# A change to a kernel

A Trainium2 kernel in Tile. Each change is traced through the code before it is run; then its result is given, and at the end why.

## The reference

~~~python
import jax, jax.numpy as jnp
from jax import lax
import numpy as np
D_MODEL = 1024
BATCH = 1
SEQ = 512
DEPTH = 2
N_META = 16
N_A_LAYERS = DEPTH // 2
N_B_LAYERS = DEPTH - N_A_LAYERS
POOL_WINDOWS = (2, 4, 8, 16)
POOL_GROUP = D_MODEL // len(POOL_WINDOWS)
SB_HEADS = 16
SB_HEAD_DIM = D_MODEL // SB_HEADS
Q_BLOCK = 128
PEER_HEADS = 8
PEER_N_KEYS = 128
PEER_N_EXPERTS = PEER_N_KEYS * PEER_N_KEYS
PEER_TOPK = 16
PEER_QUERY_DIM = 256
PEER_HALF = PEER_QUERY_DIM // 2
PEER_CHUNK = 16
EPS = 1e-6
kernel_name = "yoco_pool_stickbreak_peer"
def rmsnorm(x, g):
    xf = x.astype(jnp.float32)
    y = xf * lax.rsqrt(jnp.mean(xf * xf, axis=-1, keepdims=True) + EPS)
    return (y * g.astype(jnp.float32)).astype(x.dtype)
def pool_mixer(h, w_pool, scale):
    L = h.shape[1]
    hf = h.astype(jnp.float32)
    pos = jnp.arange(L)
    outs = []
    for g, w in enumerate(POOL_WINDOWS):
        hg = hf[..., g * POOL_GROUP:(g + 1) * POOL_GROUP]
        c = jnp.cumsum(hg, axis=1)
        c_prev = jnp.pad(c, ((0, 0), (w, 0), (0, 0)))[:, :L]
        cnt = jnp.minimum(pos + 1, w).astype(jnp.float32)[None, :, None]
        pooled = ((c - c_prev) / cnt - hg).astype(h.dtype)
        outs.append(jnp.einsum('bsc,cd->bsd', pooled, w_pool[g]))
    return jnp.concatenate(outs, axis=-1) * scale
def stick_breaking(q, k, v):
    B, L, H, dh = q.shape
    pad = (-L) % Q_BLOCK
    Lp = L + pad
    nblk = Lp // Q_BLOCK
    pw = ((0, 0), (pad, 0), (0, 0), (0, 0))
    qb = jnp.pad(q, pw).reshape(B, nblk, Q_BLOCK, H, dh).transpose(1, 0, 3, 2, 4)
    kp = jnp.pad(k, pw).transpose(0, 2, 1, 3)
    vp = jnp.pad(v, pw).transpose(0, 2, 1, 3)
    key_pos = jnp.arange(Lp)
    key_real = key_pos >= pad
    scale = SB_HEAD_DIM ** -0.5
    def block(args):
        q_blk, i = args
        q_pos = i * Q_BLOCK + jnp.arange(Q_BLOCK)
        z = jnp.einsum('bhqd,bhkd->bhqk', q_blk, kp,
                       preferred_element_type=jnp.float32) * scale
        valid = (key_pos[None, :] < q_pos[:, None]) & key_real[None, :]
        log_keep = jnp.where(valid, jax.nn.log_sigmoid(-z), 0.0)
        after = lax.cumsum(log_keep, axis=3, reverse=True) - log_keep
        log_w = jax.nn.log_sigmoid(z) + after
        wgt = jnp.where(valid, jnp.exp(log_w), 0.0)
        return jnp.einsum('bhqk,bhkd->bqhd', wgt.astype(v.dtype), vp)
    out = lax.map(block, (qb, jnp.arange(nblk)))
    out = out.transpose(1, 0, 2, 3, 4).reshape(B, Lp, H * dh)
    return out[:, pad:]
def peer(h, w_query, sub_keys, u, v):
    B, L, D = h.shape
    nchunk = L // PEER_CHUNK
    hc = h.reshape(B, nchunk, PEER_CHUNK, D).transpose(1, 0, 2, 3)
    def chunk(hx):
        q = jnp.einsum('btd,dq->btq', hx, w_query).reshape(
            B, PEER_CHUNK, PEER_HEADS, 2, PEER_HALF)
        s = jnp.einsum('bthpc,hpnc->bthpn', q, sub_keys,
                       preferred_element_type=jnp.float32)
        top_s, top_i = lax.top_k(s, PEER_TOPK)
        cand_s = (top_s[..., 0, :, None] + top_s[..., 1, None, :]).reshape(
            B, PEER_CHUNK, PEER_HEADS, PEER_TOPK * PEER_TOPK)
        cand_i = (top_i[..., 0, :, None] * PEER_N_KEYS + top_i[..., 1, None, :]).reshape(
            B, PEER_CHUNK, PEER_HEADS, PEER_TOPK * PEER_TOPK)
        best_s, best_pos = lax.top_k(cand_s, PEER_TOPK)
        expert = jnp.take_along_axis(cand_i, best_pos, axis=-1)
        gate = jax.nn.softmax(best_s, axis=-1)
        u_sel = jnp.take(u, expert, axis=0)
        v_sel = jnp.take(v, expert, axis=0)
        act = jax.nn.gelu(jnp.einsum('btd,bthkd->bthk', hx, u_sel,
                                     preferred_element_type=jnp.float32), approximate=False)
        return jnp.einsum('bthk,bthkd->btd', (gate * act).astype(h.dtype), v_sel)
    y = lax.map(chunk, hc)
    return y.transpose(1, 0, 2, 3).reshape(B, L, D)
def setup_inputs(seed: int = 0) -> dict:
    key = jax.random.key(seed)
    ks = jax.random.split(key, 16)
    f = jnp.float32
    D = D_MODEL
    nrm = lambda k, shape, s: jax.random.normal(k, shape, f) * s
    return {
        "x": jax.random.normal(ks[0], (BATCH, SEQ, D), f),
        "meta_tokens": nrm(ks[1], (N_META, D), 1.0),
        "norm_mix": 1.0 + nrm(ks[2], (DEPTH, D), 0.02),
        "norm_ffn": 1.0 + nrm(ks[3], (DEPTH, D), 0.02),
        "pool_w": nrm(ks[4], (N_A_LAYERS, len(POOL_WINDOWS), POOL_GROUP, POOL_GROUP), POOL_GROUP ** -0.5),
        "pool_scale": 0.5 + nrm(ks[5], (N_A_LAYERS, D), 0.05),
        "kv_norm": 1.0 + nrm(ks[6], (D,), 0.02),
        "w_kv": nrm(ks[7], (D, 2 * D), D ** -0.5),
        "k_norm": 1.0 + nrm(ks[8], (SB_HEAD_DIM,), 0.02),
        "w_q": nrm(ks[9], (N_B_LAYERS, D, D), D ** -0.5),
        "q_norm": 1.0 + nrm(ks[10], (N_B_LAYERS, SB_HEAD_DIM), 0.02),
        "w_o": nrm(ks[11], (N_B_LAYERS, D, D), D ** -0.5),
        "peer_wq": nrm(ks[12], (DEPTH, D, PEER_HEADS * PEER_QUERY_DIM), D ** -0.5),
        "peer_keys": nrm(ks[13], (DEPTH, PEER_HEADS, 2, PEER_N_KEYS, PEER_HALF), PEER_HALF ** -0.5),
        "peer_u": nrm(ks[14], (DEPTH, PEER_N_EXPERTS, D), D ** -0.5),
        "peer_v": nrm(ks[15], (DEPTH, PEER_N_EXPERTS, D), 0.25),
    }
def reference(x, meta_tokens, norm_mix, norm_ffn, pool_w, pool_scale, kv_norm, w_kv, k_norm,
              w_q, q_norm, w_o, peer_wq, peer_keys, peer_u, peer_v):
    B = x.shape[0]
    meta = jnp.broadcast_to(meta_tokens[None].astype(x.dtype), (B, N_META, D_MODEL))
    h = jnp.concatenate([meta, x], axis=1)
    L = h.shape[1]
    k_sh = None
    v_sh = None
    for layer in range(DEPTH):
        hn = rmsnorm(h, norm_mix[layer])
        if layer < N_A_LAYERS:
            mix = pool_mixer(hn, pool_w[layer], pool_scale[layer])
        else:
            j = layer - N_A_LAYERS
            q = jnp.einsum('bld,de->ble', hn, w_q[j]).reshape(B, L, SB_HEADS, SB_HEAD_DIM)
            q = rmsnorm(q, q_norm[j])
            mix = jnp.einsum('ble,ed->bld', stick_breaking(q, k_sh, v_sh), w_o[j])
        h = h + mix
        h = h + peer(rmsnorm(h, norm_ffn[layer]), peer_wq[layer], peer_keys[layer],
                     peer_u[layer], peer_v[layer])
        if layer == N_A_LAYERS - 1:
            kv = jnp.einsum('bld,de->ble', rmsnorm(h, kv_norm), w_kv)
            k_sh = rmsnorm(kv[..., :D_MODEL].reshape(B, L, SB_HEADS, SB_HEAD_DIM), k_norm)
            v_sh = kv[..., D_MODEL:].reshape(B, L, SB_HEADS, SB_HEAD_DIM)
    return h[:, N_META:]
_drawn_inputs = setup_inputs
def setup_inputs(seed=0):
    import zlib
    import numpy as np
    out = dict(_drawn_inputs(seed))
    spreads = {}
    factors = {'norm_mix': 2.785, 'kv_norm': 3.449, 'k_norm': 6.424, 'q_norm': 6.15}
    for name, (base, spread) in spreads.items():
        noise = np.random.default_rng([zlib.crc32(name.encode()), seed]).standard_normal(out[name].shape)
        drawn = base * np.exp(spread * noise) if base else spread * noise
        out[name] = __import__('jax').numpy.asarray(drawn.astype(out[name].dtype))
    for name, factor in factors.items():
        out[name] = (out[name] * factor).astype(out[name].dtype)
    return out
~~~

## The kernel

This version passes the check below. Parts that the changes do not touch are left out, as marked.

~~~python
from contextlib import ExitStack
import concourse.bass as bass
import concourse.tile as tile
from concourse import mybir
from concourse._compat import with_exitstack
from concourse.masks import make_identity
F32 = mybir.dt.float32
F32R = mybir.dt.float32r
F16 = mybir.dt.float16
BF = mybir.dt.bfloat16
I32 = mybir.dt.int32
U32 = mybir.dt.uint32
AF = mybir.ActivationFunctionType
ALU = mybir.AluOpType
AX = mybir.AxisListType
PSUM = bass.MemoryType.PSUM
DRAM = bass.MemoryType.DRAM
P = 128
D = 1024
KC = D // P
S = 512
NT = S // P
NM = 16
H = 8
# ... lines 25 to 27 left out
AH = 16
DH = 64
EPS = 1e-6
LOWEST = -3.0e38
GSCALE = 32768.0
# ... lines 33 to 41 left out
@with_exitstack
def trunk_kernel(ctx: ExitStack, tc: tile.TileContext, x, meta, norm_mix, norm_ffn, pool_w, pool_scale,
                 kv_norm, w_kv, k_norm, w_q, q_norm, w_o, peer_wq, peer_keys, peer_ut, peer_uv, out):
    nc = tc.nc
    v, sc, pe, gp, sy = nc.vector, nc.scalar, nc.tensor, nc.gpsimd, nc.sync
    cp = ctx.enter_context(tc.tile_pool(name="cp", bufs=1))
    dram = ctx.enter_context(tc.tile_pool(name="dram", bufs=1, space=DRAM))
    def const(shape, dt, name):
        return cp.tile(shape, dt, name=name)
    ident = const([P, P], F32, "ident")
    make_identity(nc, ident)
    iota_f = const([P, P], F32, "iota_f")
    gp.iota(iota_f, pattern=[[1, P]], base=0, channel_multiplier=0, allow_small_or_imprecise_dtypes=True)
    iota_x = const([P, P, TG], F16, "iota_x")
    v.tensor_copy(iota_x, iota_f.unsqueeze(2).to_broadcast([P, P, TG]))
    iota_b = const([P, TK], BF, "iota_b")
    v.tensor_copy(iota_b, iota_f[:, :TK])
    mhalf = const([P, 8], F32, "mhalf")
    gp.memset(mhalf, -0.5)
    hx = [const([P, D], F32, f"hx{i}") for i in range(NT)]
    hm = const([P, D], F32, "hm")
    for i in range(NT):
        sy.dma_start(hx[i], x[0, i * P:(i + 1) * P, :])
    sy.dma_start(hm, meta)
    def bcast_row(pool, row, name, **kw):
        n = row.shape[-1]
# ... lines 68 to 95 stand in the diff
                kk = 4 * b + k
                pe.transpose(pt[:, k, :], xn[:, kk * P:(kk + 1) * P], ident)
            hs = hi[:, 4 * b:4 * b + 4, i * P:(i + 1) * P]
            sc.activation(hs, pt, AF.Copy)
            v.tensor_sub(lo[:, 4 * b:4 * b + 4, i * P:(i + 1) * P], pt, hs.bitcast(F32))
    def transposed_meta(psp, xn, dst):
        pt = psp.tile([P, 4, P], F32, name="pt", bufs=2)
        pm = pt.rearrange("p a b -> p (a b)")[:, :KC * NM].rearrange("p (k t) -> p k t", k=KC)
        for k in range(KC):
            pe.transpose(pm[:, k, :], xn[:NM, k * P:(k + 1) * P], ident[:NM, :NM])
        v.tensor_copy(dst, pm)
    def mm3(ps, whi, wlo, xhi, xlo, kc):
        for k in range(kc):
            pe.matmul(ps, whi(k), xhi(k), start=k == 0, stop=False)
            pe.matmul(ps, whi(k), xlo(k), start=False, stop=False)
# ... lines 111 to 177 stand in the diff
        nd = len(dense)
        c0 = len(gathered) * P
        ND = nd * P
        NB = ND // TB
        gout = dram.tile([P, NB, NK, TB], F32, name=f"gout{layer}")
        aout = [dram.tile([P, ND], F32, name=f"aout{layer}_{j}") for j in range(NK)]
        with ExitStack() as cl:
            kp = cl.enter_context(tc.tile_pool(name="kp", bufs=1))
            hn_nat = {}
            hi = kp.tile([P, KC, S], F32R, name="hn_hi")
            lo = kp.tile([P, KC, S], F32R, name="hn_lo")
            xtm = kp.tile([P, KC, NM], F32, name="hn_m") if with_meta else None
            keep = set(gathered) | ({NT} if with_meta else set())
# ... lines 191 to 208 stand in the diff
            psu = cl.enter_context(tc.tile_pool(name="psu", bufs=2, space=PSUM))
            gr = cl.enter_context(tc.tile_pool(name="gr", bufs=1))
            paced, vmark, amark, pmark = [], [], [], []
            def load_w(src):
                w = up.tile([P, KC, P], F32, name="w32", bufs=W32)
                sy.dma_start(w, src)
                whi = up.tile([P, KC, P], F32R, name="w_hi", bufs=2)
                wlo = up.tile([P, KC, P], F32R, name="w_lo", bufs=2)
                amark.append(sc.activation(whi, w, AF.Copy))
                paced.append(gp.tensor_sub(wlo, w, whi.bitcast(F32)))
                return w, whi, wlo
            def u_step(j, spill):
                w, whi, wlo = load_w(peer_ut[layer, j])
                ps = psu.tile([P, S], F32, name="psu")
                pmark.append(mm3(ps[:, :ND], lambda k: whi[:, k, :], lambda k: wlo[:, k, :],
                                 lambda k: hi[:, k, c0:], lambda k: lo[:, k, c0:], KC))
                ac = up.tile([P, ND], F32, name="ac", bufs=4)
                sc.activation(ac, ps[:, :ND], AF.Gelu)
                if spill:
                    sc.dma_start(aout[j], ac)
                return ac
            def gather_rows(i, h, i1, i2, gate, ns, acc, first):
                ef = gr.tile([P, TK], F32, name="ef", bufs=2)
                v.tensor_scalar(ef, i1, float(NK), float(layer * NE), ALU.mult, ALU.add)
                ei = gr.tile([P, TK], I32, name=f"ei{i}_{h}")
                v.tensor_add(ei, ef, i2)
                def fetch(s0):
                    pair = []
                    for q in range(2):
                        row = gr.tile([P, 2 * D], F32, name="row", bufs=4)
# ... lines 239 to 244 left out
                def dot(pair):
                    dots = gr.tile([P, 2], F32, name="dots", bufs=2)
                    for q in range(2):
                        prod = gr.tile([P, D], BF, name="prod")
                        with tc.issue_after(vmark[-1].ins):
                            v.scalar_tensor_tensor(prod, pair[q][:, :D], 1.0, hn_nat[i], ALU.mult, ALU.mult,
                                                   accum_out=dots[:, q:q + 1])
# ... lines 252 to 279 left out
            with ExitStack() as c1:
                tp = c1.enter_context(tc.tile_pool(name="tp", bufs=1))
                ps1 = c1.enter_context(tc.tile_pool(name="ps1", bufs=2, space=PSUM))
# ... lines 283 to 361 left out
                with tc.tile_pool(name="qp", bufs=1) as qp:
# ... lines 363 to 375 left out
                            qt = qp.tile([P, S], F32, name="qt", bufs=3)
# ... lines 377 to 415 left out
                def build_gates(n, i1, i2, gate):
# ... lines 417 to 444 left out
                    for t0 in range(0, P, TG):
# ... lines 446 to 453 left out
                        waiting.append((t0, ab))
# ... lines 455 to 483 left out
            with tc.tile_pool(name="vp", bufs=2) as vp, tc.tile_pool(name="psv", bufs=1, space=PSUM) as psv:
# ... lines 485 to 498 left out
                def v_step(j):
# ... lines 500 to 518 left out
                    whi = vp.tile([P, ND], F32R, name="wt_hi")
                    wlo = vp.tile([P, ND], F32R, name="wt_lo")
                    sc.activation(whi, wt, AF.Copy)
                    vmark.append(v.tensor_sub(wlo, wt, whi.bitcast(F32)))
                    for n in range(nd):
                        ts = slice(n * P, (n + 1) * P)
                        for wp, vq, st, en in ((whi, vhi, j == vs[0], False), (whi, vlo, False, False),
                                               (wlo, vhi, False, j == vs[-1])):
                            for half in range(2):
                                pe.matmul(y[n][half], wp[:, ts], vq[:, half * 512:(half + 1) * 512],
# ... lines 529 to 532 left out
                    else:
                        v_step(j)
                    tu += ucost
                    while tr < tu and row_step():
                        tr += ROW_PERIOD[1] / 4
                while row_step():
                    pass
                for n, i in enumerate(dense):
                    for half in range(2):
                        cs = slice(half * 512, (half + 1) * 512)
                        v.tensor_add(hx[i][:, cs], hx[i][:, cs], y[n][half])
            if with_meta:
                rp = cl.enter_context(tc.tile_pool(name="rp", bufs=1))
                rps = cl.enter_context(tc.tile_pool(name="rps", bufs=1, space=PSUM))
                pi = rp.tile([P, 1], I32, name="pi")
                gp.iota(pi, pattern=[[0, 1]], base=0, channel_multiplier=1)
                pj = rp.tile([P, 1], I32, name="pj")
                v.tensor_scalar(pj, pi, NM - 1, None, ALU.bitwise_and)
                pf = rp.tile([P, 1], F32, name="pf")
                v.tensor_copy(pf, pj)
                rr = rp.tile([P, H, NM], F32, name="rr")
                v.tensor_scalar(rr, iota_f[:, :NM].unsqueeze(1).to_broadcast([P, H, NM]), pf, None,
                                ALU.is_equal)
                for half in range(2):
                    cs = slice(half * 512, (half + 1) * 512)
# ... lines 558 to 605 stand in the diff
            gq = kvp.tile([P, 1], F32, name="gq")
            for t, src in ((gk, k_norm), (gq, q_norm[0])):
                for half in range(2):
# ... lines 609 to 716 stand in the diff
    peer(0, True)
    attention()
    peer(1, False)
    for i in range(NT):
        sy.dma_start(out[0, i * P:(i + 1) * P, :], hx[i])
def kernel(x, meta_tokens, norm_mix, norm_ffn, pool_w, pool_scale, kv_norm, w_kv, k_norm,
           w_q, q_norm, w_o, peer_wq, peer_keys, peer_u, peer_v):
    import numpy as np
    import concourse.bacc as bacc
    from concourse.bass_utils import run_bass_kernel_spmd
    ins = dict(
        x=x,
        meta=np.tile(meta_tokens, (H, 1)),
        norm_mix=norm_mix, norm_ffn=norm_ffn, pool_w=pool_w, pool_scale=pool_scale,
        kv_norm=kv_norm, w_kv=w_kv, k_norm=k_norm, w_q=w_q, q_norm=q_norm, w_o=w_o,
        peer_wq=np.asarray(peer_wq).reshape(2, KC, P, 2 * H, P).transpose(0, 3, 2, 1, 4),
        peer_keys=np.asarray(peer_keys).reshape(2, 2 * H, NK, P).transpose(0, 3, 1, 2),
        peer_ut=np.asarray(peer_u).reshape(2, NK, NK, KC, P).transpose(0, 1, 4, 3, 2),
        peer_uv=np.concatenate([peer_u, peer_v], axis=2).reshape(2 * NE, 2 * D),
    )
    nc = bacc.Bacc("TRN2", target_bir_lowering=False, num_devices=1)
    arrays, args = {}, []
    for name, a in ins.items():
        a = np.ascontiguousarray(a)
        arrays[f"in_{name}_dram"] = a
        args.append(nc.dram_tensor(f"in_{name}_dram", a.shape, mybir.dt.from_np(a.dtype),
                                   kind="ExternalInput").ap())
    out = nc.dram_tensor("out_0_dram", (1, S, D), F32, kind="ExternalOutput").ap()
# ... lines 745 to 748 left out
~~~

## The check

Each version is built for the chip and then run in the instruction-level simulator with its race detector on. The run must end, and the outputs must be finite and agree with the reference within bounds. A version can fail by a data race, a semaphore race, a deadlock, NaN or inf, wrong values, a read of memory that it has not written, or a refusal by the build. The simulator fills memory that was never written with NaN and refuses most reads of bytes that still belong to an earlier tile. Tile gives a tile its slot at its first write; tiles of one tag take their slots in the order in which the code first writes them, while other ready work may be reordered; a deadlock over slots is found when the kernel is built.

## Change 1, to the kernel above

~~~diff
--- before.py
+++ after.py
@@ -68,28 +68,15 @@
         t = pool.tile([P, n], F32, name=name, **kw)
         sy.dma_start(t, bass.AP(tensor=row.tensor, offset=row.offset, ap=[[0, P], [1, n]]))
         return t
-    def rstd_of(pool, tiles):
-        ss = pool.tile([P, 8], F32, name="ss")
+    def rstd_of(pool, t):
         junk = pool.tile([P, D], BF, name="junk")
-        for i, t in enumerate(tiles):
-            sc.activation(junk, t, AF.Square, accum_out=ss[:, i:i + 1])
-        n = len(tiles)
-        va = pool.tile([P, 8], F32, name="va")
-        gp.tensor_scalar(va[:, :n], ss[:, :n], 1.0 / D, EPS, ALU.mult, ALU.add)
-        r = pool.tile([P, 8], F32, name="rstd")
-        gp.tensor_tensor(r[:, :n], va[:, :n], mhalf[:, :n], ALU.pow)
+        ss = pool.tile([P, 2], F32, name="ss")
+        sc.activation(junk, t, AF.Square, accum_out=ss[:, 0:1])
+        gp.tensor_scalar(ss[:, 1:2], ss[:, 0:1], 1.0 / D, EPS, ALU.mult, ALU.add)
+        r = pool.tile([P, 1], F32, name="rstd")
+        gp.tensor_tensor(r, ss[:, 1:2], mhalf[:, :1], ALU.pow)
         return r
-    def normed(pool, t, r, i, g, **kw):
-        o = pool.tile([P, D], F32, name="xn", **kw)
-        v.scalar_tensor_tensor(o, t, r[:, i:i + 1], g, ALU.mult, ALU.mult)
-        return o
-    def split(pool, src, shape, name, lo_eng=None, bufs=None):
-        hi = pool.tile(shape, F32R, name=name + "_hi", bufs=bufs)
-        lo = pool.tile(shape, F32R, name=name + "_lo", bufs=bufs)
-        sc.activation(hi, src, AF.Copy)
-        (lo_eng or v).tensor_sub(lo, src, hi.bitcast(F32))
-        return hi, lo
-    def transposed_split(pool, psp, xn, hi, lo, i):
+    def transposed_split(psp, xn, hi, lo, i):
         for b in range(2):
             pt = psp.tile([P, 4, P], F32, name="pt", bufs=2)
             for k in range(4):
@@ -111,67 +98,74 @@
             last = pe.matmul(ps, wlo(k), xhi(k), start=False, stop=k == kc - 1)
         return last
     def pool_mixer():
-        with tc.tile_pool(name="pm", bufs=1) as sp, tc.tile_pool(name="pmps", bufs=2, space=PSUM) as psp:
-            g = bcast_row(sp, norm_mix[0], "gmix")
-            scale = bcast_row(sp, pool_scale[0], "pscale")
-            pw = sp.tile([P, 4, 2, 256], F32, name="pw")
+        with tc.tile_pool(name="pm", bufs=1) as s1, tc.tile_pool(name="pm2", bufs=2) as sp, \
+                tc.tile_pool(name="pmps", bufs=2, space=PSUM) as psp:
+            g = bcast_row(s1, norm_mix[0], "gmix")
+            scale = bcast_row(s1, pool_scale[0], "pscale")
+            pw = s1.tile([P, 4, 2, 256], F32, name="pw")
             sy.dma_start(pw, pool_w[0].rearrange("g (c p) d -> p g c d", p=P))
             L = S + NM
-            xt = sp.tile([P, KC, L], F32, name="xt")
-            tiles = hx + [hm]
-            r = rstd_of(sp, tiles)
-            for i in range(NT):
-                xn = normed(sp, hx[i], r, i, g, bufs=2)
+            rc = s1.tile([P, 4, NM], F32, name="rc")
+            for gi in range(4):
+                w = 2 << gi
+                for t in range(w):
+                    gp.memset(rc[:, gi, t:t + 1], 1.0 / min(t + 1, w))
+            sums = [s1.tile([P, KC, L], F32, name=f"sum{gi}") for gi in range(5)]
+            pooled = s1.tile([P, KC, L], F32, name="pooled")
+            rep = s1.tile([P, KC, H, NM], F32, name="rep")
+            def normed_t(t, n, cols):
+                r = rstd_of(sp, t)
+                xn = sp.tile([P, D], F32, name="xn")
+                v.scalar_tensor_tensor(xn, t, r, g, ALU.mult, ALU.mult)
                 for b in range(2):
                     pt = psp.tile([P, 4, P], F32, name="pt")
                     for k in range(4):
                         kk = 4 * b + k
-                        pe.transpose(pt[:, k, :], xn[:, kk * P:(kk + 1) * P], ident)
-                    sc.activation(xt[:, 4 * b:4 * b + 4, NM + i * P:NM + (i + 1) * P], pt, AF.Copy)
-            xnm = normed(sp, hm, r, NT, g, bufs=2)
-            transposed_meta(psp, xnm, xt[:, :, :NM])
-            rc = sp.tile([P, 4, NM], F32, name="rc")
-            for gi in range(4):
-                w = 2 << gi
-                for t in range(w):
-                    gp.memset(rc[:, gi, t:t + 1], 1.0 / min(t + 1, w))
-            src = xt
-            bufs2 = [sp.tile([P, KC, L], F32, name="wa"), sp.tile([P, KC, L], F32, name="wb")]
-            pt_ = sp.tile([P, KC, L], F32, name="pooled")
-            for gi in range(4):
-                w = 2 << gi
-                h = w // 2
-                dst = bufs2[gi % 2]
-                k0 = 2 * gi
-                v.tensor_copy(dst[:, k0:, :h], src[:, k0:, :h])
-                v.tensor_add(dst[:, k0:, h:], src[:, k0:, h:], src[:, k0:, :L - h])
-                ks = slice(k0, k0 + 2)
-                t0 = sp.tile([P, 2, NM], F32, name="t0")
-                v.tensor_tensor(t0[:, :, :w], dst[:, ks, :w],
-                                rc[:, gi, :w].unsqueeze(1).to_broadcast([P, 2, w]), ALU.mult)
-                v.tensor_sub(pt_[:, ks, :w], t0[:, :, :w], xt[:, ks, :w])
-                v.scalar_tensor_tensor(pt_[:, ks, w:], dst[:, ks, w:], 1.0 / w, xt[:, ks, w:],
-                                       ALU.mult, ALU.subtract)
-                src = dst
-            pm_rep = sp.tile([P, KC, H, NM], F32, name="pmrep")
-            v.tensor_copy(pm_rep, pt_[:, :, :NM].unsqueeze(2).to_broadcast([P, KC, H, NM]))
-            for i in range(NT + 1):
+                        pe.transpose(pt[:, k, :n], xn[:n, kk * P:(kk + 1) * P], ident[:n, :n])
+                    sc.activation(sums[0][:, 4 * b:4 * b + 4, cols], pt[:, :, :n], AF.Copy)
+            def pool_cols(a, b):
+                for gi in range(4):
+                    w = 2 << gi
+                    h = w // 2
+                    src, dst = sums[gi], sums[gi + 1]
+                    k0 = 2 * gi
+                    ks = slice(k0, k0 + 2)
+                    if a == 0:
+                        v.tensor_copy(dst[:, k0:, :h], src[:, k0:, :h])
+                        v.tensor_add(dst[:, k0:, h:b], src[:, k0:, h:b], src[:, k0:, :b - h])
+                        t0 = sp.tile([P, 2, NM], F32, name="t0")
+                        v.tensor_tensor(t0[:, :, :w], dst[:, ks, :w],
+                                        rc[:, gi, :w].unsqueeze(1).to_broadcast([P, 2, w]), ALU.mult)
+                        v.tensor_sub(pooled[:, ks, :w], t0[:, :, :w], sums[0][:, ks, :w])
+                        if b > w:
+                            v.scalar_tensor_tensor(pooled[:, ks, w:b], dst[:, ks, w:b], 1.0 / w,
+                                                   sums[0][:, ks, w:b], ALU.mult, ALU.subtract)
+                    else:
+                        v.tensor_add(dst[:, k0:, a:b], src[:, k0:, a:b], src[:, k0:, a - h:b - h])
+                        v.scalar_tensor_tensor(pooled[:, ks, a:b], dst[:, ks, a:b], 1.0 / w,
+                                               sums[0][:, ks, a:b], ALU.mult, ALU.subtract)
+            def mix(t, lhsT):
                 for half in range(2):
                     ps = psp.tile([P, 512], F32, name="pmix")
                     for gg in range(2):
                         gi = 2 * half + gg
                         for c in range(2):
-                            if i < NT:
-                                lhsT = pt_[:, 2 * gi + c, NM + i * P:NM + (i + 1) * P]
-                            else:
-                                lhsT = pm_rep[:, 2 * gi + c].rearrange("p g t -> p (g t)")
-                            pe.matmul(ps[:, gg * 256:(gg + 1) * 256], lhsT, pw[:, gi, c, :],
+                            pe.matmul(ps[:, gg * 256:(gg + 1) * 256], lhsT(2 * gi + c), pw[:, gi, c, :],
                                       start=c == 0, stop=c == 1)
                     cs = slice(half * 512, (half + 1) * 512)
-                    mx = sp.tile([P, 512], F32, name="mx", bufs=2)
+                    mx = sp.tile([P, 512], F32, name="mx")
                     v.tensor_mul(mx, ps, scale[:, cs])
-                    t = hx[i] if i < NT else hm
                     gp.tensor_add(t[:, cs], t[:, cs], mx)
+            normed_t(hm, NM, slice(0, NM))
+            pool_cols(0, NM)
+            v.tensor_copy(rep, pooled[:, :, :NM].unsqueeze(2).to_broadcast([P, KC, H, NM]))
+            for i in range(NT):
+                cols = slice(NM + i * P, NM + (i + 1) * P)
+                normed_t(hx[i], P, cols)
+                pool_cols(cols.start, cols.stop)
+                mix(hx[i], lambda k: pooled[:, k, cols])
+                if i == 0:
+                    mix(hm, lambda k: rep[:, k].rearrange("p g t -> p (g t)"))
     def peer(layer, with_meta):
         gathered = list(GATHERED)
         dense = [i for i in range(NT) if i not in gathered]
@@ -191,18 +185,18 @@
             for i in keep:
                 hn_nat[i] = kp.tile([P, D], F32, name=f"hnat{i}")
             ym = kp.tile([P, D], F32, name="ym") if with_meta else None
-            with tc.tile_pool(name="pn", bufs=1) as sp, tc.tile_pool(name="pnps", bufs=2, space=PSUM) as psp:
-                g = bcast_row(sp, norm_ffn[layer], "gffn")
+            with tc.tile_pool(name="pn", bufs=2) as sp, tc.tile_pool(name="pnps", bufs=2, space=PSUM) as psp:
+                g = bcast_row(sp, norm_ffn[layer], "gffn", bufs=1)
                 tiles = hx + ([hm] if with_meta else [])
-                r = rstd_of(sp, tiles)
                 for i, t in enumerate(tiles):
+                    r = rstd_of(sp, t)
                     if i in keep:
                         xn = hn_nat[i]
                     else:
                         xn = sp.tile([P, D], F32, name="xn", bufs=2)
-                    v.scalar_tensor_tensor(xn, t, r[:, i:i + 1], g, ALU.mult, ALU.mult)
+                    v.scalar_tensor_tensor(xn, t, r, g, ALU.mult, ALU.mult)
                     if i < NT:
-                        transposed_split(sp, psp, xn, hi, lo, i)
+                        transposed_split(psp, xn, hi, lo, i)
                     else:
                         transposed_meta(psp, xn, xtm)
             up = cl.enter_context(tc.tile_pool(name="up", bufs=1))
@@ -558,48 +552,14 @@
                     ps = rps.tile([P, 512], F32, name=f"rps{half}")
                     pe.matmul(ps, rr.rearrange("p g t -> p (g t)"), ym[:, cs], start=True, stop=True)
                     v.tensor_add(hm[:, cs], hm[:, cs], ps)
-    def norm_transposed(sp, psp, gain, hi, lo, metas=None):
-        g = bcast_row(sp, gain, "gkv", bufs=2)
-        tiles = hx + ([hm] if metas is not None else [])
-        r = rstd_of(sp, tiles)
-        for i, t in enumerate(tiles):
-            xn = normed(sp, t, r, i, g, bufs=2)
-            if i < NT:
-                transposed_split(sp, psp, xn, hi, lo, i)
-            else:
-                pt = psp.tile([P, 4, P], F32, name="pt", bufs=2)
-                pm = pt.rearrange("p a b -> p (a b)")[:, :KC * NM].rearrange("p (k t) -> p k t", k=KC)
-                for k in range(KC):
-                    pe.transpose(pm[:, k, :], xn[:NM, k * P:(k + 1) * P], ident[:NM, :NM])
-                sc.activation(metas[0], pm, AF.Copy)
-                v.tensor_sub(metas[1], pm, metas[0].bitcast(F32))
-    def load_half(sp, src):
-        w = sp.tile([P, KC, 512], F32, name="wn32", bufs=2)
-        sy.dma_start(w, src.rearrange("(k p) n -> p k n", p=P))
-        whi = sp.tile([P, KC, 512], F32R, name="wn_hi", bufs=1)
-        wlo = sp.tile([P, KC, 512], F32R, name="wn_lo", bufs=1)
-        sc.activation(whi, w, AF.Copy)
-        v.tensor_sub(wlo, w, whi.bitcast(F32))
-        return whi, wlo
-    def head_normed(sp, psp, ps, n, dstT, half, gcol, cols):
-        sq = sp.tile([P, 512], F32, name="sq", bufs=2)
-        sc.activation(sq[:n], ps[:n], AF.Square)
-        ss = sp.tile([P, 8], F32, name="hss", bufs=2)
-        v.tensor_reduce(ss[:n], sq[:n].rearrange("p (h c) -> p h c", c=DH), AX.X, ALU.add)
-        gp.tensor_scalar(ss[:n], ss[:n], 1.0 / DH, EPS, ALU.mult, ALU.add)
-        rs = sp.tile([P, 8], F32, name="hrs", bufs=2)
-        gp.tensor_tensor(rs[:n], ss[:n], mhalf[:n], ALU.pow)
-        kn = sp.tile([P, 512], F32, name="kn", bufs=2)
-        v.tensor_tensor(kn[:n].rearrange("p (h c) -> p h c", c=DH), ps[:n].rearrange("p (h c) -> p h c", c=DH),
-                        rs[:n].unsqueeze(2).to_broadcast([n, 8, DH]), ALU.mult)
-        pt = psp.tile([P, 4, P], F32, name="pt", bufs=2)
-        for q in range(4):
-            pe.transpose(pt[:, q, :n], kn[:n, q * P:(q + 1) * P], ident[:n, :n])
-        return sc.activation(dstT[:, 4 * half:4 * half + 4, cols], pt[:, :, :n], AF.Copy, scale=gcol)
+    CW = 256
+    HC = CW // DH
     def attention():
         with ExitStack() as ca:
             kvp = ca.enter_context(tc.tile_pool(name="kvp", bufs=1))
-            kt = kvp.tile([P, KC, NM + S], F32, name="kt")
+            kz = kvp.tile([P, KC, 2, S], F32, name="kz")
+            gp.memset(kz, 0.0)
+            kzm = kvp.tile([P, KC, P], F32, name="kzm")
             qt = kvp.tile([P, KC, S], F32, name="qt")
             vv = [kvp.tile([P, D], F32, name=f"vv{i}") for i in range(NT + 1)]
             gk = kvp.tile([P, 1], F32, name="gk")
@@ -609,108 +569,201 @@
                     sy.dma_start(t[half * DH:(half + 1) * DH, :],
                                  bass.AP(tensor=src.tensor, offset=src.offset, ap=[[1, DH], [1, 1]]))
             v.tensor_scalar(gq, gq, DH ** -0.5, None, ALU.mult)
-            with tc.tile_pool(name="kvw", bufs=1) as sp, tc.tile_pool(name="kvps", bufs=2, space=PSUM) as psp:
-                for which in ("kv", "q"):
-                    hi = sp.tile([P, KC, S], F32R, name="n_hi")
-                    lo = sp.tile([P, KC, S], F32R, name="n_lo")
-                    metas = None
-                    if which == "kv":
-                        metas = (sp.tile([P, KC, NM], F32R, name="m_hi"), sp.tile([P, KC, NM], F32R, name="m_lo"))
-                    norm_transposed(sp, psp, kv_norm if which == "kv" else norm_mix[1], hi, lo, metas)
-                    for quarter in range(4 if which == "kv" else 2):
-                        src = w_kv if which == "kv" else w_q[0]
-                        whi, wlo = load_half(sp, src[:, quarter * 512:(quarter + 1) * 512])
-                        for i in range(NT + (which == "kv")):
-                            n = P if i < NT else NM
-                            ps = psp.tile([P, 512], F32, name="pp", bufs=3)
-                            if i < NT:
-                                xh = lambda k: hi[:, k, i * P:(i + 1) * P]
-                                xl = lambda k: lo[:, k, i * P:(i + 1) * P]
-                            else:
-                                xh = lambda k: metas[0][:, k, :]
-                                xl = lambda k: metas[1][:, k, :]
-                            mm3(ps[:n], xh, xl, lambda k: whi[:, k, :], lambda k: wlo[:, k, :], KC)
-                            if which == "q":
-                                last = head_normed(sp, psp, ps, n, qt, quarter, gq, slice(i * P, (i + 1) * P))
-                            elif quarter < 2:
-                                cols = slice(NM + i * P, NM + (i + 1) * P) if i < NT else slice(0, NM)
-                                head_normed(sp, psp, ps, n, kt, quarter, gk, cols)
-                            else:
-                                sc.activation(vv[i][:n, (quarter - 2) * 512:(quarter - 1) * 512], ps[:n], AF.Copy)
+            own = kvp.tile([P, AH], F32, name="own")
+            pi = kvp.tile([P, 1], I32, name="pi")
+            gp.iota(pi, pattern=[[0, 1]], base=0, channel_multiplier=1)
+            pj = kvp.tile([P, 1], I32, name="pj")
+            v.tensor_scalar(pj, pi, 4, None, ALU.logical_shift_right)
+            pf = kvp.tile([P, 1], F32, name="pf")
+            v.tensor_copy(pf, pj)
+            for g in range(2):
+                v.tensor_scalar(own[:, 8 * g:8 * g + 8], iota_f[:, :8], pf, None, ALU.is_equal)
+            with tc.tile_pool(name="kvw", bufs=2) as sp, tc.tile_pool(name="kvc", bufs=1) as s1, \
+                    tc.tile_pool(name="kvps", bufs=4, space=PSUM) as psp:
+                gkv = s1.tile([P, KC], F32, name="gkv")
+                gmx = s1.tile([P, KC], F32, name="gmx")
+                for t, src in ((gkv, kv_norm), (gmx, norm_mix[1])):
+                    sy.dma_start(t, bass.AP(tensor=src.tensor, offset=src.offset, ap=[[1, P], [P, KC]]))
+                hi = s1.tile([P, KC, S + P], F32R, name="n_hi")
+                lo = s1.tile([P, KC, S + P], F32R, name="n_lo")
+                for i, t in enumerate(hx + [hm]):
+                    r = rstd_of(sp, t)
+                    xn = sp.tile([P, D], F32, name="xn")
+                    v.tensor_scalar(xn, t, r, None, ALU.mult)
+                    transposed_split(psp, xn, hi, lo, i)
+                def load_chunk(src, c, g):
+                    w = sp.tile([P, KC, CW], F32, name="wn32")
+                    sy.dma_start(w, src[:, c * CW:(c + 1) * CW].rearrange("(k p) n -> p k n", p=P))
+                    whi = sp.tile([P, KC, CW], F32R, name="wn_hi")
+                    wlo = sp.tile([P, KC, CW], F32R, name="wn_lo")
+                    for k in range(KC):
+                        sc.activation(whi[:, k], w[:, k], AF.Copy, scale=g[:, k:k + 1])
+                        v.scalar_tensor_tensor(wlo[:, k], w[:, k], g[:, k:k + 1], whi[:, k].bitcast(F32),
+                                               ALU.mult, ALU.subtract)
+                    return whi, wlo
+                def project(i, w):
+                    ps = psp.tile([P, CW], F32, name="pp")
+                    cols = slice(i * P, (i + 1) * P)
+                    mm3(ps, lambda k: hi[:, k, cols], lambda k: lo[:, k, cols],
+                        lambda k: w[0][:, k, :], lambda k: w[1][:, k, :], KC)
+                    return ps
+                def head_normed(i, c, ps, which):
+                    sq = sp.tile([P, CW], F32, name="sq")
+                    sc.activation(sq, ps, AF.Square)
+                    ss = sp.tile([P, 8], F32, name="hss")
+                    v.tensor_reduce(ss[:, :HC], sq.rearrange("p (h c) -> p h c", c=DH), AX.X, ALU.add)
+                    gp.tensor_scalar(ss[:, :HC], ss[:, :HC], 1.0 / DH, EPS, ALU.mult, ALU.add)
+                    rs = sp.tile([P, 8], F32, name="hrs")
+                    gp.tensor_tensor(rs[:, :HC], ss[:, :HC], mhalf[:, :HC], ALU.pow)
+                    if which == "k" and i == NT:
+                        gp.tensor_mul(rs[:, :HC], rs[:, :HC], own[:, c * HC:(c + 1) * HC])
+                    kn = sp.tile([P, CW], F32, name="kn")
+                    v.tensor_tensor(kn.rearrange("p (h c) -> p h c", c=DH), ps.rearrange("p (h c) -> p h c", c=DH),
+                                    rs[:, :HC].unsqueeze(2).to_broadcast([P, HC, DH]), ALU.mult)
+                    pt = psp.tile([P, 4, P], F32, name="pt", bufs=2)
+                    for q in range(2):
+                        pe.transpose(pt[:, q, :], kn[:, q * P:(q + 1) * P], ident)
+                    prs = slice(2 * c, 2 * c + 2)
+                    cols = slice(i * P, (i + 1) * P)
+                    if which == "q":
+                        return sc.activation(qt[:, prs, cols], pt[:, :2], AF.Copy, scale=gq)
+                    if i == NT:
+                        return sc.activation(kzm[:, prs, :], pt[:, :2], AF.Copy, scale=gk)
+                    v.tensor_scalar(kz[DH:, prs, 1, cols], pt[DH:, :2], gk[DH:], None, ALU.mult)
+                    return sc.activation(kz[:DH, prs, 0, cols], pt[:DH, :2], AF.Copy, scale=gk[:DH])
+                for c in range(D // CW):
+                    for which, src, base, g, n in (("k", w_kv, 0, gkv, NT + 1), ("q", w_q[0], 0, gmx, NT)):
+                        w = load_chunk(src, c, g)
+                        for i in range(n):
+                            head_normed(i, c, project(i, w), which)
+                for c in range(D // CW):
+                    w = load_chunk(w_kv, D // CW + c, gkv)
+                    cs = slice(c * CW, (c + 1) * CW)
+                    for i in range(NT + 1):
+                        ps = project(i, w)
+                        if i < NT:
+                            last = sc.activation(vv[i][:, cs], ps, AF.Copy)
+                        else:
+                            v.tensor_tensor(vv[i][:, cs].rearrange("p (h c) -> p h c", c=DH),
+                                            ps.rearrange("p (h c) -> p h c", c=DH),
+                                            own[:, c * HC:(c + 1) * HC].unsqueeze(2).to_broadcast([P, HC, DH]),
+                                            ALU.mult)
             op = ca.enter_context(tc.tile_pool(name="op", bufs=1))
             ohi = op.tile([P, KC, S], F32R, name="o_hi")
             olo = op.tile([P, KC, S], F32R, name="o_lo")
-            with tc.tile_pool(name="at", bufs=2) as sp, tc.tile_pool(name="atc", bufs=1) as sc1, \
-                    tc.tile_pool(name="atps", bufs=5, space=PSUM) as psz, \
-                    tc.tile_pool(name="atpo", bufs=2, space=PSUM) as pso:
-                ntri = sc1.tile([P, P], F32, name="ntri")
+            with tc.tile_pool(name="at", bufs=3) as sp, tc.tile_pool(name="atc", bufs=1) as s1, \
+                    tc.tile_pool(name="atps", bufs=4, space=PSUM) as psz, \
+                    tc.tile_pool(name="atpo", bufs=2, space=PSUM) as pso, \
+                    tc.tile_pool(name="atpm", bufs=1, space=PSUM) as psm:
+                ntri = s1.tile([P, P], F32, name="ntri")
                 gp.memset(ntri, -1.0)
                 gp.affine_select(out=ntri, in_=ntri, pattern=[[-1, P]], compare_op=ALU.is_ge, fill=0.0,
                                  base=0, channel_multiplier=1)
-                nones = sc1.tile([P, P], F32, name="nones")
+                nones = s1.tile([P, P], F32, name="nones")
                 gp.memset(nones, -1.0)
-                negm = sc1.tile([P, P], F32, name="negm")
+                ident_b = s1.tile([P, P], BF, name="ident_b")
+                v.tensor_copy(ident_b, ident)
+                negm = s1.tile([P, P], BF, name="negm")
                 gp.memset(negm, 0.0)
                 gp.affine_select(out=negm, in_=negm, pattern=[[1, P]], compare_op=ALU.is_ge, fill=-1.0e30,
                                  base=-1, channel_multiplier=-1)
+                ntrim = s1.tile([P, P], F32, name="ntrim")
+                v.tensor_tensor(ntrim.rearrange("p (h t) -> p h t", t=NM), ntri.rearrange("p (h t) -> p h t", t=NM),
+                                own[:, :8].unsqueeze(2).to_broadcast([P, 8, NM]), ALU.mult)
+                nsel = s1.tile([P, 8, 8, NM], F32, name="nsel")
+                gp.memset(nsel, 0.0)
+                for h in range(8):
+                    gp.memset(nsel[:, h, h, :], -1.0)
                 with tc.issue_after(last.ins):
                     tables = sc.preload_act_table_set("natural_log_exp_and_others")
+                def soft(z, wd):
+                    r = sp.tile([P, 512], F32, name="r")[:, :wd]
+                    e = sp.tile([P, 512], F32, name="e")[:, :wd]
+                    spl = sp.tile([P, 512], F32, name="spl", bufs=4)[:, :wd]
+                    v.tensor_scalar(r, z, 0.0, None, ALU.max)
+                    v.scalar_tensor_tensor(e, r, -2.0, z, ALU.mult, ALU.add)
+                    sc.activation(e, e, AF.Exp)
+                    sc.activation(e, e, AF.Ln, bias=1.0)
+                    gp.tensor_add(spl, r, e)
+                    return spl
+                def diagonal(t):
+                    gp.affine_select(out=t[:, :P], in_=t[:, :P], pattern=[[1, P]], compare_op=ALU.is_ge,
+                                     fill=0.0, base=-1, channel_multiplier=-1)
+                def more(out, lhsT, rhs):
+                    pe.matmul(out, lhsT, rhs, start=False, stop=True, skip_group_check=True)
                 with tc.issue_after(tables.ins):
-                    for hd in range(AH):
-                        pr, base = hd // 2, DH * (hd % 2)
-                        hs = slice(base, base + DH)
-                        ws = {}
-                        run = None
-                        for kb in range(NT - 1, -2, -1):
-                            n = P if kb >= 0 else NM
-                            q0 = max(kb, 0) * P
-                            wd = S - q0
-                            kcols = slice(NM + kb * P, NM + (kb + 1) * P) if kb >= 0 else slice(0, NM)
-                            zt = psz.tile([P, 512], F32, name="z")
-                            z = zt[:n, :wd]
-                            pe.matmul(z, kt[hs, pr, kcols], qt[hs, pr, q0:], start=True, stop=True)
-                            e = sp.tile([P, 512], F32, name="e")[:n, :wd]
-                            spl = sp.tile([P, 512], F32, name="spl")[:n, :wd]
-                            sc.activation(e, z, AF.Abs)
-                            sc.activation(e, e, AF.Exp, scale=-1.0)
-                            sc.activation(e, e, AF.Ln, bias=1.0)
-                            v.scalar_tensor_tensor(spl, z, 0.0, e, ALU.max, ALU.add)
-                            if kb >= 0:
-                                gp.affine_select(out=spl[:, :P], in_=spl[:, :P], pattern=[[1, P]],
-                                                 compare_op=ALU.is_ge, fill=0.0, base=-1, channel_multiplier=-1)
-                            pe.matmul(z, ntri[:n, :n], spl, start=False, stop=True, skip_group_check=True)
-                            if run is not None:
-                                o = P if kb >= 0 else 0
-                                pe.matmul(zt[:n, o:wd], nones[:, :n], run, start=False, stop=True,
-                                          skip_group_check=True)
-                            if kb >= 0:
-                                pe.matmul(zt[:, :P], ident, negm, start=False, stop=True, skip_group_check=True)
-                            wg = sp.tile([P, 512], F32, name=f"wg{kb}")[:n, :wd]
-                            sc.activation(wg, z, AF.Exp)
-                            ws[kb] = (wg, q0, n)
-                            if kb == NT - 1:
-                                run = spl
-                            elif kb >= 0:
-                                nr = sp.tile([P, 512], F32, name="run")[:, :wd]
-                                gp.tensor_copy(nr[:, :P], spl[:, :P])
-                                gp.tensor_add(nr[:, P:], spl[:, P:], run)
-                                run = nr
-                        if hd % 2 == 0:
-                            po = pso.tile([P, 512], F32, name="po")
-                        for kb in range(-1, NT):
-                            wg, q0, n = ws[kb]
-                            pe.matmul(po[hs, q0:], vv[kb if kb >= 0 else NT][:n, hd * DH:(hd + 1) * DH], wg,
-                                      start=kb < 0, stop=kb == NT - 1, skip_group_check=True)
-                        if hd % 2 == 1:
-                            sc.activation(ohi[:, pr, :], po, AF.Copy)
-                            v.tensor_sub(olo[:, pr, :], po, ohi[:, pr, :].bitcast(F32))
-            with tc.tile_pool(name="wo", bufs=1) as sp, tc.tile_pool(name="wops", bufs=2, space=PSUM) as psp:
-                for half in range(2):
-                    cs = slice(half * 512, (half + 1) * 512)
-                    whi, wlo = load_half(sp, w_o[0][:, cs])
+                    for g in range(2):
+                        zm = psm.tile([P, S], F32, name="zm")
+                        for q in range(4):
+                            pe.matmul(zm, kzm[:, 4 * g + q, :], qt[:, 4 * g + q, :], start=q == 0, stop=q == 3)
+                        accs = []
+                        for q in range(4):
+                            pr = 4 * g + q
+                            ws = [{}, {}]
+                            runs = [None, None]
+                            for kb in range(NT - 1, -1, -1):
+                                q0 = kb * P
+                                wd = S - q0
+                                for a in range(2):
+                                    zt = psz.tile([P, S], F32, name="z")
+                                    z = zt[:, :wd]
+                                    pe.matmul(z, kz[:, pr, a, q0:q0 + P], qt[:, pr, q0:], start=True, stop=True)
+                                    spl = soft(z, wd)
+                                    diagonal(spl)
+                                    more(z, ntri, spl)
+                                    run = runs[a]
+                                    if run is None:
+                                        runs[a] = spl
+                                    else:
+                                        more(zt[:, P:wd], nones, run)
+                                        nr = sp.tile([P, S], F32, name=f"run{a}", bufs=2)[:, :wd]
+                                        gp.tensor_copy(nr[:, :P], spl[:, :P])
+                                        gp.tensor_add(nr[:, P:], spl[:, P:], run)
+                                        runs[a] = nr
+                                    more(zt[:, :P], ident_b, negm)
+                                    wg = sp.tile([P, wd], F32, name=f"wg{a}_{kb}", bufs=2)
+                                    sc.activation(wg, z, AF.Exp)
+                                    ws[a][kb] = wg
+                            if q == 0:
+                                splm = soft(zm, S)
+                                more(zm, ntrim, splm)
+                            for a in range(2):
+                                more(zm, nsel[:, 2 * q + a].rearrange("p h t -> p (h t)"), runs[a])
+                            po = pso.tile([P, S], F32, name="po")
+                            for kb in range(NT):
+                                for a in range(2):
+                                    hd = 2 * pr + a
+                                    pe.matmul(po[a * DH:(a + 1) * DH, kb * P:], vv[kb][:, hd * DH:(hd + 1) * DH],
+                                              ws[a][kb], start=kb == 0, stop=kb == NT - 1, skip_group_check=True)
+                            acc = sp.tile([P, S], F32, name="acc", bufs=5)
+                            sc.activation(acc, po, AF.Copy)
+                            accs.append(acc)
+                        wm = sp.tile([P, S], F32, name="wm", bufs=1)
+                        sc.activation(wm, zm, AF.Exp)
+                        for q in range(4):
+                            pr = 4 * g + q
+                            po = pso.tile([P, S], F32, name="po")
+                            for a in range(2):
+                                hd = 2 * pr + a
+                                pe.matmul(po[a * DH:(a + 1) * DH, :], vv[NT][:, hd * DH:(hd + 1) * DH], wm,
+                                          start=True, stop=True)
+                            v.tensor_add(accs[q], accs[q], po)
+                            sc.activation(ohi[:, pr, :], accs[q], AF.Copy)
+                            gp.tensor_sub(olo[:, pr, :], accs[q], ohi[:, pr, :].bitcast(F32))
+            with tc.tile_pool(name="wo", bufs=2) as sp, tc.tile_pool(name="wops", bufs=4, space=PSUM) as psp:
+                for c in range(D // CW):
+                    cs = slice(c * CW, (c + 1) * CW)
+                    w = sp.tile([P, KC, CW], F32, name="wo32")
+                    sy.dma_start(w, w_o[0][:, cs].rearrange("(k p) n -> p k n", p=P))
+                    whi = sp.tile([P, KC, CW], F32R, name="wo_hi")
+                    wlo = sp.tile([P, KC, CW], F32R, name="wo_lo")
+                    for k in range(0, KC, 4):
+                        sc.activation(whi[:, k:k + 4], w[:, k:k + 4], AF.Copy)
+                        v.tensor_sub(wlo[:, k:k + 4], w[:, k:k + 4], whi[:, k:k + 4].bitcast(F32))
                     for i in range(NT):
-                        ps = psp.tile([P, 512], F32, name="pp", bufs=3)
-                        mm3(ps, lambda k: ohi[:, k, i * P:(i + 1) * P], lambda k: olo[:, k, i * P:(i + 1) * P],
+                        cols = slice(i * P, (i + 1) * P)
+                        ps = psp.tile([P, CW], F32, name="pp")
+                        mm3(ps, lambda k: ohi[:, k, cols], lambda k: olo[:, k, cols],
                             lambda k: whi[:, k, :], lambda k: wlo[:, k, :], KC)
                         v.tensor_add(hx[i][:, cs], hx[i][:, cs], ps)
     pool_mixer()
~~~

### Trace

1. The diff, hunk by hunk.
 - `rstd_of` handles one tile at a time with `ss` [P,2]. `normed` and `split` disappear, and `transposed_split` loses its pool argument.
 - `pool_mixer` keeps `sums[0..4]`, `pooled` and `rep`, and works by column block. PSUM tags are `pt` and `pmix`.
 - `peer`'s norm loop calls `rstd_of` per tile, with pool `pn` at bufs=2.
 - Attention: `kt` becomes zero-padded `kz` [P,8,2,512] plus `kzm`. New: `own`, gains folded into weights, 256-column chunks, a meta score tile `zm` per 8 heads, `nsel`, `ntrim`, `acc`, `wm`. `w_o` is chunked.

2. Norm. `sc.activation(junk, t, AF.Square, accum_out=ss[:, 0:1])` writes column 0. GpSimd writes column 1 from it, then `r`. All three are SBUF tiles, so GpSimd may touch them. Every column is written before it is read.

3. Pool mixer, first trip `pool_cols(0, 16)`. For gi=0, w=2 and h=1: column 0 is copied and columns 1..15 add `src[0:15]`. For gi=3, w=16 and h=8: `dst[:, 6:, 8:16]` adds `src[:, 6:, 0:8]`. The `b > w` branch is skipped, and `t0[:, :, :16]` covers all of `pooled[:, 6:8, :16]`. Then `rep` reads `pooled[:, :, :16]`; for gi=0 columns 0..1 come from `t0` and 2..15 from the `b > w` branch, so nothing is unwritten.

4. Later trips: i=0 has a=16, b=144. gi=3 reads `sums[3][:, 6:, 8:136]`; columns 8..15 came from the meta trip and 16..135 from gi=2 of this trip, whose k0=4 includes rows 6 and 7. The last trip, a=400 and b=528, ends at L=528. `normed_t(hx[i])` precedes `mix(hx[i])`, and hm is normed before `mix(hm, ...)`. The two `pmix` column halves run one after the other, so the second `start` clears bits only after the first sum is complete.

5. `own`. Partition p of hm holds meta token p mod 16, from `np.tile(meta_tokens, (H, 1))`. `pj` = p>>4, and `own[:, 8g+j]` is 1 where p>>4 equals j. Do all 128 rows of hm stay replicated through the mixer and `peer(0)`? `rep` repeats each token eight times, and `rr` sums over p mod 16 into all (g,t) rows. They do.

6. Gains. `ap=[[1, P], [P, KC]]` puts element k*128+p at [p,k], matching "(k p) n -> p k n". Is the strided last dim legal? The Trainium skill says such a DMA lowers to one descriptor per element: 1024 in all, about 64 per engine, far below 65,535. Any further builder objection is not visible. The fold is exact in form: `whi` = w·g rounded, `wlo` = w·g − whi. The kv and q norms share the same h, so one ungained transpose serves both.

7. Heads. Chunk c holds 4 heads, two pairs, and `prs` is 2c..2c+1. `kz[:DH, prs, 0, cols]` and `kz[DH:, prs, 1, cols]` fill opposite halves; the memset to 0.0 supplies the others. `pt[:, :2]` is exactly what the two transposes wrote. VectorE has one PSUM tensor there and a pointer scalar `gk[DH:]` on the same partitions. For hm, row p of `kn` survives only in the head with index mod 8 equal to p>>4, so four matmuls into `zm` give row 16j+t the score of head 8g+j.

8. Space at `kvw`, in bytes per partition. cp: 21,568 + 256·TG. kvp: 32,768+4,096+16,384+20,480+about 224 = 73,952. kvw: 4,096 junk + 8,192 xn + 49,152 weights + 4,096 sq and kn + about 256 = 65,792. kvc: 40,960+64 = 41,024. The sum is 202,336+256·TG against about 212,800. TG's line is left out. The old code at this place needed about 126,152+53,760+21,568 = 201,480+256·TG and fitted, so TG is at most 44. As the stride in `range(0, P, TG)` with [P,P,TG] blocks it is plausibly a divisor of 128, hence at most 32: 210,528 fits.

9. Space at `at`: r and e 12,288, spl 8,192, runs 8,192, wg 2·2·5,120 = 20,480, acc 10,240, wm 2,048, constants 6,144, op 32,768, kvp 73,952, cp 21,568: 195,872 + 256·TG, which is 204,064 at 32. PSUM is 4+2+1 = 7 banks; `kvps` is 4+2 = 6; `pmps` 4. All fit in 8.

10. `soft`. r = max(z,0), e = −2r+z = −|z|, then ln(1+exp(e))+r, the softplus. The Exp argument is never positive, so no overflow. GpSimd sees only r, e and spl, all SBUF; z reaches VectorE and PE only.

11. Sums by hand. kb=3: wd=128, runs = spl. kb=2: wd=256, `zt[:, 128:256]` takes `nones` with a 128-wide run; `nr` is 256 wide. kb=0: 512 wide. `ntri` is −1 for p≥c, the inclusive suffix that log_w needs. `negm` is −1e30 where c≤p; bf16 holds that magnitude, and identity times it is added to finite scores. Exp then gives 0.

12. Meta. `splm` reads `zm` at q=0 before any `more(zm, ...)`, so it is softplus of raw scores. `ntrim` is `ntri` times `own` by column head, hence block-diagonal. `nsel[:, 2q+a]` subtracts the full run from just that head's 16 rows. `wm` comes after q=3. Masked `vv[NT]` picks the right rows. Meta keys precede every real query, so no mask is missing.

13. PSUM bits. `z` and `zm` start with a full-width first matmul. `po` halves lie in quadrants 0-1 and 2-3; kb=0 writes all 512 columns with start for each. The skill's clearing by bank and quadrant leaves the other half alone. No clear hits an open sum.

14. Slots. Does spl with bufs=4 lock? The fifth (kb=1, a=0) needs the first, last read by `nr` at kb=2, already earlier in the code. run0 with 2: kb=0 needs kb=2's, last read at kb=1; the next pair's kb=1 needs the old kb=0's, read by `nsel` before. acc with 5: four held, the fifth is g=1's first, and the next waits on g=0's `olo`, which is earlier. zm with 1 waits on `wm` of g=0. No cycle.

15. Names. `normed`, `load_half`, `norm_transposed` have no printed callers left. `split` could be called in left-out lines; that cannot be seen, and the printed peer code does its own splitting. `last` is the final `vv` activation and feeds `issue_after`. In `w_o`, chunks of 256 columns cover 1024 and `hx[i][:, cs]` matches [P,256].

16. No fault is found. The riskiest new access is the shared `zm` bank accumulated across four pairs; `splm = soft(zm, S)` at q=0, before the first `more`, and the disjoint rows of `nsel` close it. What remains is the tight space and the strided gain load. The forecast is that the version passes.

Verdict before the run: it passes the check (chance of passing: 80 in 100).

### Result

The version passed the check.

## Why change 1 passed

A near version produced NaN or inf:

~~~text
NonfiniteError: dt.float32@z_16356_set:[[512, 128], [1, 128]]_acted has 88 nonfinite elements, 0.537109375%
~~~

From that version to this one:

~~~diff
--- before.py
+++ after.py
@@ -662,4 +662,10 @@
                 nones = s1.tile([P, P], F32, name="nones")
                 gp.memset(nones, -1.0)
+                ident_b = s1.tile([P, P], BF, name="ident_b")
+                v.tensor_copy(ident_b, ident)
+                negm = s1.tile([P, P], BF, name="negm")
+                gp.memset(negm, 0.0)
+                gp.affine_select(out=negm, in_=negm, pattern=[[1, P]], compare_op=ALU.is_ge, fill=-1.0e30,
+                                 base=-1, channel_multiplier=-1)
                 ntrim = s1.tile([P, P], F32, name="ntrim")
                 v.tensor_tensor(ntrim.rearrange("p (h t) -> p h t", t=NM), ntri.rearrange("p (h t) -> p h t", t=NM),
@@ -715,7 +721,7 @@
                                         gp.tensor_add(nr[:, P:], spl[:, P:], run)
                                         runs[a] = nr
+                                    more(zt[:, :P], ident_b, negm)
                                     wg = sp.tile([P, wd], F32, name=f"wg{a}_{kb}", bufs=2)
                                     sc.activation(wg, z, AF.Exp)
-                                    diagonal(wg)
                                     ws[a][kb] = wg
                             if q == 0:
~~~

The place most easily broken is the Exp of the diagonal block. For a masked entry (key at or after query), `diagonal(spl)` has zeroed every softplus that `ntri` would sum, so nothing is subtracted and `z` stays the raw score. The gains `'k_norm': 6.424, 'q_norm': 6.15` make raw scores large: at 64 dimensions and scale 1/8, a spread of roughly 39.5, so values above about 88, where fp32 exp overflows, are expected.

`more(zt[:, :P], ident_b, negm)` adds -1e30 to those entries before `sc.activation(wg, z, AF.Exp)`, which then gives 0. Unmasked entries have their own softplus subtracted, so their argument is not positive.

The near version ran Exp first and `diagonal(wg)` afterwards. Its message fits: an activated `z` of 128 rows by 128 columns at row step 512, the width of the kb=3 block, with 88 of 16,384 values nonfinite, 0.537109375%. The later fill would have zeroed them, but the check refuses inf on the way. The rule comes from the message and the check's text; the overflow follows from the code. Harm on a chip was not run; likely none, since the select replaces the values. The kernel before the change had the same guard with `ident` and an F32 `negm`.

The trace in hindsight. Step 11 decided it: -1e30 through `ident_b`, then "Exp then gives 0". It does not say what the mask prevents, namely overflow of a raw score, and step 16 ranks `zm` as the riskiest access instead. Step 10's "no overflow" concerns only the softplus and is right there. Its closing "z reaches VectorE and PE only" is false: `sc.activation(wg, z, AF.Exp)` reads `z` on ScalarE, the very access that decides this change. ScalarE may read PSUM, and GpSimd indeed never touches `z`, so nothing fails by it.

Two numbers slip in step 8: 53,760 for the old `kvp` leaves out the 8 bytes of `gk` and `gq`, and "126,152" for the old `kvw` recounts to 126,176 bytes unpadded; the bound on TG stays 44. The other recounted space sums agree.

Step 8 rested on the left-out TG line and a guess at a divisor; step 15 on unseen callers of `split`; step 6 on builder behaviour for the strided gain load. The pass settles all three for build and simulator.

To carry over. When a masked softmax-like weight is reworked, check that the mask reaches the argument before Exp, using the test's real score range; zeroing after Exp still leaves an inf on the way.
